# A change to a kernel

A Trainium2 kernel in Tile for eight cores. Each change is traced through the code before it is run; then its result is given, and at the end why.

## The inputs

From the reference program:

~~~python
D_MODEL = 1024
BATCH = 1
SEQ = 256
DEPTH = 2
HEAD_DIM = 64
QBLOCK = 128
A_HEADS = 8
A_KV = 2
A_WINDOW = 128
B_HEADS = 8
B_KV = 2
CMP_BLOCK = 32
CMP_STRIDE = 16
CMP_HIDDEN = 128
SEL_BLOCK = 64
SEL_TOPN = 16
B_WINDOW = 512
SEL_QCHUNK = 16
C_HEADS = 8
BRANCH_WIDTH = 512
N_BRANCH = 3
REL_BUCKETS = 32
REL_MAX_DIST = 128
D_FF = 2816
FFN_RES = 0.5
N_SUB = 3
EPS = 1e-6
IN_WIDTH = (A_HEADS + 2 * A_KV) * HEAD_DIM + (B_HEADS + 6 * B_KV) * HEAD_DIM + 3 * B_HEADS + 3 * C_HEADS * HEAD_DIM + N_BRANCH * D_MODEL
kernel_name = "hybrid_gated_swa_nsa_stickbreak_macaron"
_drawn_inputs = setup_float32
def setup_float32(seed: int = 0) -> dict:
    key = jax.random.key(0)
    ks = jax.random.split(key, 20)
    f32 = jnp.float32
    def nrm(k, shape, scale):
        return jax.random.normal(k, shape, f32) * scale
    D = D_MODEL
    return {
        "x": nrm(ks[0], (BATCH, SEQ, D), 1.0),
        "c": nrm(ks[1], (BATCH, D), 1.0),
        "rel_bias": nrm(ks[2], (REL_BUCKETS, A_HEADS + B_HEADS), 0.5),
        "ada_w": nrm(ks[3], (DEPTH, D, N_SUB * 3 * D), 0.5 * D ** -0.5),
        "ada_b": nrm(ks[4], (DEPTH, N_SUB * 3 * D), 0.02),
        "ln_pre": 1.0 + nrm(ks[5], (DEPTH, N_SUB, D), 0.02),
        "ln_post": 1.0 + nrm(ks[6], (DEPTH, N_SUB, D), 0.02),
        "ffn_w_gate": nrm(ks[7], (DEPTH, 2, D, D_FF), D ** -0.5),
        "ffn_w_up": nrm(ks[8], (DEPTH, 2, D, D_FF), D ** -0.5),
        "ffn_w_down": nrm(ks[9], (DEPTH, 2, D_FF, D), D_FF ** -0.5),
        "w_in": nrm(ks[10], (DEPTH, D, IN_WIDTH), D ** -0.5),
        "attn_sinks": nrm(ks[11], (DEPTH, A_HEADS), 1.0),
        "cmp_pos": nrm(ks[12], (DEPTH, 2, CMP_BLOCK, HEAD_DIM), 0.1),
        "cmp_w1": nrm(ks[13], (DEPTH, 2, CMP_BLOCK * HEAD_DIM, CMP_HIDDEN), (CMP_BLOCK * HEAD_DIM) ** -0.5),
        "cmp_w2": nrm(ks[14], (DEPTH, 2, CMP_HIDDEN, HEAD_DIM), CMP_HIDDEN ** -0.5),
        "w_branch": nrm(ks[15], (DEPTH, N_BRANCH, BRANCH_WIDTH, D), BRANCH_WIDTH ** -0.5),
        "w_out": nrm(ks[16], (DEPTH, D, D), D ** -0.5),
    }
def setup_float32(seed=0):
    import zlib
    import numpy as np
    out = dict(_drawn_inputs(seed))
    spreads = {}
    factors = {'ln_pre': 4.462, 'ln_post': 5.434, 'attn_sinks': 5.002, 'cmp_pos': 4.661}
    for name, (base, spread) in spreads.items():
        noise = np.random.default_rng([zlib.crc32(name.encode()), seed]).standard_normal(out[name].shape)
        drawn = base * np.exp(spread * noise) if base else spread * noise
        out[name] = __import__('jax').numpy.asarray(drawn.astype(out[name].dtype))
    for name, factor in factors.items():
        out[name] = (out[name] * factor).astype(out[name].dtype)
    return out
def setup_inputs():
    return {k: jnp.asarray(v).astype(jnp.bfloat16) for k, v in setup_float32(0).items()}
~~~

## The kernel

This version passes the check below. Parts that the changes do not touch are left out, as marked.

~~~python
import numpy as np
import math
import concourse.bass as bass
from concourse import mybir
F32 = mybir.dt.float32
F16 = mybir.dt.float16
BF = mybir.dt.bfloat16
I32 = mybir.dt.int32
ACT = mybir.ActivationFunctionType
ALU = mybir.AluOpType
AX = mybir.AxisListType
G8 = [list(range(8))]
NEG = -1e30
EPS = 1e-6
IN_FLIGHT = 4.0
FF = 352
FT = [(0, 128), (128, 128), (256, 96)]
def input_shard_spec():
    c8 = ("core_a", "core_b", "hbm")
    return {
        "c": (None, c8),
        "ada_w": (None, c8, None),
        "ffn_w_gate": (None, None, None, c8),
        "ffn_w_up": (None, None, None, c8),
        "ffn_w_down": (None, None, c8, None),
        "w_branch": (None, None, None, c8),
        "w_out": (None, c8, None),
    }
def _buckets(dist):
    max_exact, nb, md = 16, 32, 128
    d = np.maximum(dist, 0)
    ratio = np.log(np.maximum(d, 1).astype(np.float32) / np.float32(max_exact)).astype(np.float32) / np.float32(math.log(md / max_exact))
    large = np.minimum(max_exact + (ratio * np.float32(nb - max_exact)).astype(np.int32), nb - 1)
    return np.where(d < max_exact, d, large)
def _consts():
# ... lines 36 to 45 left out
    cst = np.zeros((128, 688), np.float32)
# ... lines 47 to 59 left out
    c16[:, 128:] = np.tile(np.eye(16), (8, 1))
    cmpk = (np.arange(16)[None] * 16 + 31 <= q[:, None]).astype(np.float32)
    return oh.astype(bf), cst.astype(bf), c16, cmpk
def kernel(tc, ins, outs):
    nc = tc.nc
    V, S, P, GP, SY = nc.vector, nc.scalar, nc.tensor, nc.gpsimd, nc.sync
# ... lines 66 to 69 left out
    c16_d = nc.inline_tensor(c16_np, name="cst16_c")
    cmpk_d = nc.inline_tensor(cmpk_np, name="cmpk_c")
    pid = SY.partition_id()
    grp = pid // 4
    def bc(ap, shape, axis):
        return ap.unsqueeze(axis).broadcast_to(shape)
    import contextlib
    with contextlib.ExitStack() as st:
        wp = st.enter_context(tc.sbuf_pool(name="wp", bufs=1))
        fp = st.enter_context(tc.sbuf_pool(name="fp", bufs=3))
        mp_ = st.enter_context(tc.sbuf_pool(name="mp", bufs=1))
        adap = st.enter_context(tc.sbuf_pool(name="adap", bufs=3))
        sp = st.enter_context(tc.sbuf_pool(name="sp", bufs=1))
        xp = st.enter_context(tc.sbuf_pool(name="xp", bufs=2))
        pm = st.enter_context(tc.psum_pool(name="pm", bufs=6))
        ps = st.enter_context(tc.psum_pool(name="ps", bufs=2))
        dr = st.enter_context(tc.tile_pool(name="dr", bufs=1, space=bass.MemoryType.DRAM))
        def mm(dtype=F32):
            n = 512 if dtype == F32 else 1024
            return pm.tile([128, n], dtype, name="mmt", tag="mm")
        def small():
            return ps.tile([128, 512], F32, name="smt", tag="sm")
        dep_sync = mybir.DependencyInfo(mybir.DependencyClass.Sync, mybir.DependencyReason.DATA)
        queue = []
        def ld(out, in_, us):
            i = SY.dma_start(out=out, in_=in_)
            acc = us
            for prev, pus in reversed(queue):
                acc += pus
                if acc > IN_FLIGHT:
                    tc.add_manual_dep(i.ins, prev.ins.name, dep_sync, reason="bound the loads in flight")
                    break
            queue.append((i, us))
            return i
        cv = wp.tile([128, 1], BF, name="cv")
        SY.dma_start(out=cv[:], in_=ins["c"][0].rearrange("(p o) -> p o", o=1))
        cst = wp.tile([128, 688], BF, name="cst")
        SY.dma_start(out=cst[:], in_=cst_d[:, :])
        c16 = wp.tile([128, 144], F16, name="c16")
        SY.dma_start(out=c16[:], in_=c16_d[:, :])
        identb, onesb, flipb = cst[:, 0:128], cst[:, 128:256], cst[:, 544:672]
        ident16, sel16 = c16[:, 0:128], c16[:, 128:144]
        ada0a = wp.tile([128, 2048], BF, name="ada0a")
        SY.dma_start(out=ada0a[:], in_=ins["ada_w"][0][:, 0:2048])
        xn = wp.tile([128, 2, 1024], BF, name="xn")
        for a in range(2):
            SY.dma_start(out=xn[:, a, :], in_=ins["x"][0, a * 128:(a + 1) * 128, :])
        vec = [wp.tile([128, 128], BF, name=f"vec{i}") for i in range(2)]
        for l, nm in enumerate(("ln_pre", "ln_post")):
            SY.dma_start(out=vec[l][0:72, :], in_=ins["ada_b"][l].rearrange("(r c) -> r c", c=128))
            SY.dma_start(out=vec[l][72:120, :], in_=ins[nm][:, :, :].rearrange("l i (k c) -> (l i k) c", c=128))
        xon = wp.tile([16, 2, 1024], BF, name="xon")
        for a in range(2):
            SY.dma_start(out=xon[:, a, :], in_=ins["x"][0, bass.ds(pid * 16 + a * 128, 16), :])
        ffw = {}
        def load_ffn(l, j):
            g = fp.tile([128, 8, FF], BF, name=f"wg{l}{j}", tag="wg")
            u = fp.tile([128, 8, FF], BF, name=f"wu{l}{j}", tag="wu")
            d = fp.tile([128, 3, 1024], BF, name=f"wd{l}{j}", tag="wd")
            for nm, t in (("ffn_w_gate", g), ("ffn_w_up", u)):
                src = ins[nm][l, j].rearrange("(k p) f -> p k f", p=128)
                for k0 in (0, 4):
                    ld(t[:, k0:k0 + 4, :], src[:, k0:k0 + 4, :], 1.1)
            dv = ins["ffn_w_down"][l, j]
            ld(d[:, 0, :], dv[0:128, :], 0.8)
            ld(d[:, 1, :], dv[128:256, :], 0.8)
            ld(d[0:96, 2, :], dv[256:352, :], 0.6)
            ffw[l, j] = (g, u, d)
        mxw = {}
        def load_mix(l):
            w = mp_.tile([128, 8, 13, 64], BF, name=f"win{l}", tag="win")
            wv = ins["w_in"][l].rearrange("(k p) c -> p k c", p=128)
            h, g = pid * 64, grp * 64
            def piece(slot, off):
                ld(w[:, :, slot, :], wv[:, :, bass.ds(off, 64)], 0.73)
            piece(0, h)
            piece(1, h + 768)
            piece(2, g + 512)
            piece(3, g + 1280 + 256)
            piece(4, h + 2072)
            piece(5, g + 1280 + 512)
            piece(6, h + 2072 + 512)
            piece(7, g + 1280)
            piece(8, g + 1280 + 128)
            piece(9, g + 640)
            piece(10, g + 1280 + 384)
            piece(11, g + 1280 + 640)
            piece(12, h + 2072 + 1024)
            wg24 = mp_.tile([128, 8, 3, 8], BF, name=f"wg24{l}", tag="wg24")
            ld(wg24[:], wv[:, :, 2048:2072], 0.45)
            w1 = mp_.tile([128, 2, 16, 128], BF, name=f"cw1{l}", tag="cw1")
            w2 = mp_.tile([128, 2, 64], BF, name=f"cw2{l}", tag="cw2")
            for n in range(2):
                w1v = ins["cmp_w1"][l, n].rearrange("(c p) h -> p c h", p=128)
                for c0 in (0, 8):
                    ld(w1[:, n, c0:c0 + 8, :], w1v[:, c0:c0 + 8, :], 1.46)
                ld(w2[:, n, :], ins["cmp_w2"][l, n], 0.1)
            posr = mp_.tile([16, 2, 128], BF, name=f"posr{l}", tag="posr")
            ld(posr[:], ins["cmp_pos"][l].rearrange("n (c e) d -> c n (e d)", e=2), 0.1)
            wm = mp_.tile([128, 8, 3, 128], BF, name=f"wm{l}", tag="wm")
            for b in range(3):
                ld(wm[:, :, b, :], wv[:, :, bass.ds(pid * 128 + (3608 + b * 1024), 128)], 1.46)
            wab = mp_.tile([128, 8, 128], BF, name=f"wab{l}", tag="wab")
            wc = mp_.tile([64, 8, 128], BF, name=f"wc{l}", tag="wc")
            for b, dst in ((0, wab[0:64]), (1, wab[64:128]), (2, wc[:])):
                ld(dst, ins["w_branch"][l, b].rearrange("(r d) c -> d r c", d=64), 0.73)
            wo = mp_.tile([128, 1024], BF, name=f"wo{l}", tag="wo")
            ld(wo[:], ins["w_out"][l], 0.76)
            mxw[l] = (w, wg24, wm, w1, w2, posr, wab, wc, wo)
        def make_bias():
            rb = wp.tile([64, 2], BF, name="rb")
            V.memset(rb[:], NEG)
            SY.dma_start(out=rb[0:32, 0:1], in_=ins["rel_bias"][:, bass.ds(pid, 1)])
            SY.dma_start(out=rb[0:32, 1:2], in_=ins["rel_bias"][:, bass.ds(pid + 8, 1)])
            ohs = wp.tile([33, 2, 384], BF, name="ohs")
            SY.dma_start(out=ohs[:], in_=oh_d[:, :, :])
            V.tensor_scalar(rb[0:32, :], rb[0:32, :], 8.0, None, op0=ALU.mult)
            row = wp.tile([1, 2, 384], BF, name="row")
            for i in range(2):
                t = mm()
                P.matmul(t[0:1, 0:384], lhsT=rb[0:33, i:i + 1], rhs=ohs[:, i, :], start=True, stop=True)
                V.tensor_copy(row[:, i, :], t[0:1, 0:384])
            rd = dr.tile([2, 384], BF, name="rowd")
            GP.dma_start(out=rd[:, :], in_=row[:].rearrange("o i n -> o (i n)"))
            bt = wp.tile([128, 4, 256], BF, name="bt")
            base = rd[:, :]
            for m, i in ((0, 0), (2, 1), (3, 1)):
                src = bass.AP(base.tensor, base.offset + i * 384, [[1, 128], [1, 256]])
                GP.dma_start(out=bt[:, m, :], in_=src)
            GP.tensor_copy(bt[:, 1, :], cst[:, 256:512])
            sk = wp.tile([128, 2], F32, name="sk")
            skb = wp.tile([128, 2], BF, name="skb")
            for l in range(2):
                SY.dma_start(out=skb[:, l:l + 1], in_=ins["attn_sinks"][l:l + 1, bass.ds(pid, 1)].broadcast_to([128, 1]))
            sk8 = wp.tile([128, 2], F32, name="sk8")
            V.tensor_copy(sk[:], skb[:])
            V.tensor_scalar(sk8[:], skb[:], 8.0, None, op0=ALU.mult)
            ck = wp.tile([128, 16], F32, name="ck")
            SY.dma_start(out=ck[:], in_=cmpk_d[:, :])
            return bt, sk, sk8, ck
        def ada_chunks(l, c0, cols, nch):
            tl = []
            w = cols // nch
            for i in range(nch):
                t = adap.tile([128, 2304], BF, name="adac", tag="adac")
                ld(t[:, 0:w], ins["ada_w"][l][:, c0 + i * w:c0 + (i + 1) * w], w * 0.00078)
                tl.append((t, (c0 + i * w) // 128, w // 128))
            return tl
        bt, sk, sk8, ck = make_bias()
        load_ffn(0, 0)
        ch0b = ada_chunks(0, 2048, 3072, 2)
        load_mix(0)
        ch0c = ada_chunks(0, 5120, 4096, 2)
        load_ffn(0, 1)
        cvf = wp.tile([128, 4], F32, name="cvf")
        ch = wp.tile([128, 2], BF, name="ch")
        V.tensor_copy(cvf[:, 0:1], cv[:])
        S.activation(cvf[:, 1:2], cvf[:, 0:1], ACT.Tanh, scale=0.5)
        V.scalar_tensor_tensor(cvf[:, 2:3], cvf[:, 1:2], 1.0, cvf[:, 0:1], op0=ALU.add, op1=ALU.mult)
        V.tensor_scalar(cvf[:, 2:3], cvf[:, 2:3], 0.5, None, op0=ALU.mult)
        V.tensor_copy(ch[:, 0:1], cvf[:, 2:3])
        V.tensor_tensor(cvf[:, 3:4], cvf[:, 2:3], ch[:, 0:1], op=ALU.subtract)
        V.tensor_copy(ch[:, 1:2], cvf[:, 3:4])
        vT = [wp.tile([128, 120], F32, name=f"vT{i}") for i in range(2)]
        for i in range(2):
# ... lines 235 to 240 left out
        mod = [wp.tile([128, 72], F32, name=f"mod{l}") for l in range(2)]
        Apre = [wp.tile([128, 24], F32, name=f"Apre{l}") for l in range(2)]
        Gpost = [wp.tile([128, 24], F32, name=f"Gpost{l}") for l in range(2)]
        def ada_part(l, b0, b1, tiles):
            n = b1 - b0
            t = mm()
            for tl, f0, nb in tiles:
                for b in range(nb):
                    o = (f0 - b0 + b) * 2
                    P.matmul(t[:, o:o + 2], lhsT=tl[:, b * 128:(b + 1) * 128], rhs=ch[:], start=True, stop=True)
            mp = wp.tile([128, n], F32, name=f"modp{l}_{b0}")
            V.tensor_reduce(mp[:], t[:, 0:2 * n].rearrange("p (b o) -> p b o", o=2), axis=AX.X, op=ALU.add)
            ma = wp.tile([128, 8, n], F32, name=f"moda{l}_{b0}")
            gather(ma[:], mp[:], "R p c -> S p R c", "m")
            V.tensor_reduce(mod[l][:, b0:b1], ma[:].rearrange("p r b -> p b r"), axis=AX.X, op=ALU.add)
            V.tensor_tensor(mod[l][:, b0:b1], mod[l][:, b0:b1], vT[l][:, b0:b1], op=ALU.add)
        def gather(dst, src, pat, stream):
            with tc.collective(replica_groups=G8, shared_outs=[dst], sems=1, stream=stream) as cc:
                (s,) = cc.sems
                inc = cc.remote_dma_broadcast_einops(dst, src, remote_sem=s, repeat=pat)
                cc.wait_inc(s, inc, acquire=[dst])
        def a2a(dst, src, pat, stream):
            with tc.collective(replica_groups=G8, shared_outs=[dst], sems=1, stream=stream) as cc:
                (s,) = cc.sems
                inc = cc.remote_dma_broadcast_einops(dst, src, remote_sem=s, rearrange=pat)
                cc.wait_inc(s, inc, acquire=[dst])
        def mod_vecs(l, subs):
            m4 = mod[l][:].rearrange("p (i j k) -> p i j k", i=3, j=3)
            for i in subs:
                V.scalar_tensor_tensor(Apre[l][:, i * 8:i * 8 + 8], m4[:, i, 1, :], 1.0,
                                       vT[0][:, 72 + l * 24 + i * 8:80 + l * 24 + i * 8], op0=ALU.add, op1=ALU.mult)
        def gate_vecs(l, subs):
            m4 = mod[l][:].rearrange("p (i j k) -> p i j k", i=3, j=3)
            for i in subs:
                V.tensor_tensor(Gpost[l][:, i * 8:i * 8 + 8], m4[:, i, 2, :],
                                vT[1][:, 72 + l * 24 + i * 8:80 + l * 24 + i * 8], op=ALU.mult)
        def rsqrt(dst, x, n, tag):
            y = sp.tile([128, n], F32, name="rs_y", tag=tag + "y")
            t = sp.tile([128, n], F32, name="rs_t", tag=tag + "t")
            q = sp.tile([128, n], F32, name="rs_q", tag=tag + "q")
            V.tensor_scalar(y[:].bitcast(I32), x.bitcast(I32), -0.5, float(0x5F34FF59), op0=ALU.mult, op1=ALU.add)
            V.tensor_tensor(t[:], y[:], y[:], op=ALU.mult)
            V.scalar_tensor_tensor(t[:], t[:], -0.6973479909906037, x, op0=ALU.mult, op1=ALU.mult)
            V.scalar_tensor_tensor(q[:], t[:], 2.863814131895141, t[:], op0=ALU.add, op1=ALU.mult)
            V.scalar_tensor_tensor(q[:], q[:], 3.2522101371915575, t[:], op0=ALU.add, op1=ALU.mult)
            V.scalar_tensor_tensor(dst, q[:], 2.2143821490764046, y[:], op0=ALU.add, op1=ALU.mult)
        def sumsq(z, sq):
            P.matmul(z, lhsT=onesb, rhs=cst[:, 672:688], start=True, stop=False)
            for k in range(8):
                P.matmul(z, lhsT=onesb, rhs=sq[:, k, :], start=False, stop=(k == 7))
        ssq = wp.tile([128, 2], F32, name="ssq")
        rx = wp.tile([128, 2], F32, name="rx")
        for a in range(2):
            junk = sp.tile([128, 1024], BF, name="junk")
            S.activation(junk[:], xn[:, a, :], ACT.Square, scale=1.0 / 32.0, accum_out=ssq[:, a:a + 1])
        V.tensor_scalar(ssq[:], ssq[:], EPS, None, op0=ALU.add)
        rsqrt(rx[:], ssq[:], 2, "rx")
        dg = [wp.tile([128, 2, 128], F16, name=f"dg{a}") for a in range(2)]
        dgf = wp.tile([128, 2, 128], F32, name="dgf")
        for a in range(2):
            V.tensor_scalar(dgf[:, a, :], ident16, rx[:, a:a + 1], None, op0=ALU.mult)
            V.tensor_copy(dg[a][:, 0, :], dgf[:, a, :])
            V.tensor_tensor(dg[a][:, 1, :], dgf[:, a, :], dg[a][:, 0, :], op=ALU.subtract)
        ada_part(0, 0, 16, [(ada0a, 0, 16)])
        mod_vecs(0, [0])
        xo = [wp.tile([128, 8, 16], F32, name=f"xo{a}") for a in range(2)]
# ... lines 307 to 312 left out
        for a in range(2):
            hall[a] = sp.tile([128, 8, 8, 16], F16, name=f"hall{a}", tag=f"hall{a}")
            for half in range(2):
# ... lines 316 to 321 left out
                for kk in range(4):
                    k = half * 4 + kk
                    src = t[:, kk * 128:(kk + 1) * 128].rearrange("p (r t) -> p r t", r=8)
                    if k % 2:
                        S.activation(hall[a][:, :, k, :], src, ACT.Identity, bias=mod[0][:, k:k + 1], scale=Apre[0][:, k:k + 1])
                    else:
                        V.tensor_scalar(hall[a][:, :, k, :], src, Apre[0][:, k:k + 1], mod[0][:, k:k + 1], op0=ALU.mult, op1=ALU.add)
        def finish(a, part, l, i, nxt):
            recv = sp.tile([128, 1024], F16, name="recv", tag=f"recv{a}")
            a2a(recv[:], part[:], "R (S t) f -> S (R t) f", f"s{a}")
            yt = small()
            y = yt[:, 0:128].rearrange("p (k t) -> p k t", k=8)
            for k in range(8):
                P.matmul(y[:, k, :], lhsT=recv[:, k * 128:(k + 1) * 128], rhs=sel16, start=True, stop=True)
            sq = sp.tile([128, 8, 16], BF, name="sq", tag=f"sq{a}")
            S.activation(sq[:], y, ACT.Square)
            yg = sp.tile([128, 8, 16], F32, name="yg", tag=f"yg{a}")
            V.tensor_tensor(yg[:], y, bc(Gpost[l][:, i * 8:i * 8 + 8], [128, 8, 16], 2), op=ALU.mult)
            zt = small()
            sumsq(zt[:, 0:16], sq)
            r = sp.tile([128, 16], F32, name="r", tag=f"r{a}")
            rsqrt(r[:], zt[:, 0:16], 16, f"n{a}")
            V.tensor_tensor(yg[:], yg[:], bc(r[:], [128, 8, 16], 1), op=ALU.mult)
            V.tensor_tensor(xo[a][:], xo[a][:], yg[:], op=ALU.add)
            if nxt is None:
                return
            l2, i2 = nxt
            sq2 = sp.tile([128, 8, 16], BF, name="sq2", tag=f"sq2{a}")
            S.activation(sq2[:], xo[a][:], ACT.Square)
            xa = sp.tile([128, 8, 16], F32, name="xa", tag=f"xa{a}")
            V.tensor_tensor(xa[:], xo[a][:], bc(Apre[l2][:, i2 * 8:i2 * 8 + 8], [128, 8, 16], 2), op=ALU.mult)
            zt2 = small()
            sumsq(zt2[:, 0:16], sq2)
            r2 = sp.tile([128, 16], F32, name="r2", tag=f"r2{a}")
            rsqrt(r2[:], zt2[:, 0:16], 16, f"m{a}")
            V.tensor_tensor(xa[:], xa[:], bc(r2[:], [128, 8, 16], 1), op=ALU.mult)
            hm = sp.tile([128, 8, 16], F16, name="hm", tag=f"hm{a}")
            V.tensor_tensor(hm[:], xa[:], bc(mod[l2][:, i2 * 24:i2 * 24 + 8], [128, 8, 16], 2), op=ALU.add)
            hall[a] = sp.tile([128, 8, 8, 16], F16, name=f"hall{a}", tag=f"hall{a}")
            gather(hall[a][:].rearrange("p r k t -> p r (k t)"), hm[:].rearrange("p k t -> p (k t)"), "R p c -> S p R c", f"s{a}")
        def down(a, lhs, w, scale):
            part = sp.tile([128, 1024], F16, name="part", tag=f"part{a}")
            for h in range(2):
                d = mm()
                for n, (ap, wr) in enumerate(lhs):
                    P.matmul(d[:], lhsT=ap, rhs=wr[:, h * 512:(h + 1) * 512], start=(n == 0), stop=(n == len(lhs) - 1))
                if h == 0:
                    S.activation(part[:, 0:512], d[:], ACT.Copy)
                else:
                    V.tensor_copy(part[:, 512:1024], d[:])
            return part
        def ffn(a, l, j):
            g, u, d = ffw[l, j]
            h = hall[a]
            act = sp.tile([128, 3, 128], F16, name="act", tag=f"act{a}")
            for m, (f0, fn) in enumerate(FT):
                t = mm()
                for w, o in ((g, 0), (u, 128)):
                    for k in range(8):
                        P.matmul(t[0:fn, o:o + 128], lhsT=w[:, k, f0:f0 + fn], rhs=h[:, :, k, :], start=(k == 0), stop=(k == 7))
                th = sp.tile([128, 128], F32, name="th", tag="th", bufs=2)
                S.activation(th[0:fn, :], t[0:fn, 0:128], ACT.Tanh, scale=0.5)
                V.scalar_tensor_tensor(th[0:fn, :], th[0:fn, :], 1.0, t[0:fn, 0:128], op0=ALU.add, op1=ALU.mult)
                V.scalar_tensor_tensor(act[0:fn, m, :], th[0:fn, :], 0.5, t[0:fn, 128:256], op0=ALU.mult, op1=ALU.mult)
            return down(a, [(act[0:fn, m, :], d[0:fn, m, :]) for m, (f0, fn) in enumerate(FT)], None, 1.0)
        mixc = {}
        def mix_consts(l):
            w, wg24, wm, w1, w2, posr, wab, wc, wo = mxw[l]
            wg3 = wp.tile([128, 8, 3], BF, name=f"wg3{l}")
            vpid = V.partition_id()
            V.tensor_copy(wg3[:].unsqueeze(3), wg24[:, :, :, bass.ds(vpid, 1)])
            pT = wp.tile([128, 2, 16], BF, name=f"pT{l}")
            t = mm(BF)
            for n in range(2):
                P.transpose(t[:, n * 16:(n + 1) * 16], posr[:, n, :], identb[0:16, 0:16])
            V.tensor_copy(pT[:].rearrange("p n c -> p (n c)"), t[:, 0:32])
            hb = wp.tile([128, 2], F32, name=f"hb{l}")
            t2 = mm()
            for n in range(2):
                for c in range(16):
                    P.matmul(t2[:, n:n + 1], lhsT=w1[:, n, c, :], rhs=pT[:, n, c:c + 1], start=(c == 0), stop=(c == 15))
            V.tensor_copy(hb[:], t2[:, 0:2])
            kc2 = wp.tile([128, 2, 256], F16, name=f"kc2{l}")
            V.memset(kc2[:], 0.0)
            hid = wp.tile([128, 2, 16], F16, name=f"hid{l}")
            kcT = wp.tile([128, 16], F16, name=f"kcT{l}")
            vc = wp.tile([128, 64], F16, name=f"vc{l}")
            V.memset(vc[:], 0.0)
            pc = wp.tile([128, 128], F16, name=f"pc{l}")
            V.memset(pc[:], 0.0)
            mixc[l] = dict(wg3=wg3, hb=hb, kc2=kc2, hid=hid, kcT=kcT, vc=vc, pc=pc, qk=[None, None], v=[None, None])
        def mix(a, l, bt, sk, sk8, ck):
            w, wg24, wm, w1, w2, posr, wab, wc, wo = mxw[l]
            C = mixc[l]
            h = hall[a]
            nk = 128 * (a + 1)
            def proj(o, cols):
                for k in range(8):
                    P.matmul(o, lhsT=cols(k), rhs=h[:, :, k, :], start=(k == 0), stop=(k == 7))
            qk = sp.tile([128, 4, 128], F16, name="qk", tag=f"qk{l}{a}")
# ... lines 422 to 440 left out
            hv = sp.tile([128, 8, 8, 16], F16, name="hv", tag=f"hv{a}")
            V.tensor_copy(hv[:], h[:].rearrange("p r k t -> p k r t"))
            hv = hv[:].rearrange("p k r t -> p k (r t)")
            for k in range(8):
                P.matmul(tv[:, 0:256], lhsT=hv[:, k, :], rhs=w[:, k, 9:13, :], start=(k == 0), stop=(k == 7))
            for k in range(8):
                P.matmul(tv[:, 256:259], lhsT=hv[:, k, :], rhs=C["wg3"][:, k, :], start=(k == 0), stop=(k == 7))
            v = sp.tile([128, 4, 64], F16, name="v", tag=f"v{l}{a}")
            C["v"][a] = v
            V.tensor_copy(v[:].rearrange("p m d -> p (m d)"), tv[:, 0:256])
            gt = sp.tile([128, 3], F32, name="gt", tag=f"gt{a}")
            S.activation(gt[:], tv[:, 256:259], ACT.Tanh, scale=0.5)
            V.tensor_scalar(gt[:], gt[:], 0.5, 0.5, op0=ALU.mult, op1=ALU.add)
            sA, sB = mm(), mm()
            sA3 = sA[:, 0:2 * nk].rearrange("p (m n) -> p m n", m=2)
            sB3 = sB[:, 0:2 * nk].rearrange("p (m n) -> p m n", m=2)
            o0 = 256 - nk
            P.matmul(sA3, lhsT=flipb, rhs=bt[:, 0:2, o0:256], start=True, stop=False)
            P.matmul(sB3, lhsT=flipb, rhs=bt[:, 2:4, o0:256], start=True, stop=False)
            for kb in range(a + 1):
                kq = C["qk"][kb]
# ... lines 462 to 470 left out
            for n in range(2):
                for c in range(16):
                    src = kc2[:, n, 16 * n0 + 2 * c:16 * n0 + 2 * c + 16 * (cnt - 1) + 1:16]
                    P.matmul(th[:, n * 8:n * 8 + cnt], lhsT=w1[:, n, c, :], rhs=src, start=(c == 0), stop=(c == 15))
            hx = sp.tile([128, 2, 8], F32, name="hx", tag="hx")
            hu = sp.tile([128, 2, 8], F32, name="hu", tag="hu")
            hx_, hu_ = hx[:, :, 0:cnt], hu[:, :, 0:cnt]
            V.tensor_tensor(hx_, th[:, 0:16].rearrange("p (n c) -> p n c", n=2)[:, :, 0:cnt], bc(C["hb"][:], [128, 2, cnt], 2), op=ALU.add)
            V.tensor_tensor(hu_, hx_, hx_, op=ALU.mult)
            V.tensor_scalar(hu_, hu_, 0.044715, 1.0, op0=ALU.mult, op1=ALU.add)
            V.tensor_tensor(hu_, hu_, hx_, op=ALU.mult)
            S.activation(hu_, hu_, ACT.Tanh, scale=math.sqrt(2 / math.pi))
            V.scalar_tensor_tensor(C["hid"][:, :, n0:n1], hu_, 1.0, hx_, op0=ALU.add, op1=ALU.mult)
            tk = small()
            P.matmul(tk[64:128, 0:cnt], lhsT=w2[:, 0, :], rhs=C["hid"][:, 0, n0:n1], start=True, stop=True)
            S.activation(C["kcT"][64:128, n0:n1], tk[64:128, 0:cnt], ACT.Copy, scale=0.5)
            P.matmul(tk[0:n1, 64:128], lhsT=C["hid"][:, 1, 0:n1], rhs=w2[:, 1, :], start=True, stop=True)
            V.tensor_scalar(C["vc"][0:n1, :], tk[0:n1, 64:128], 0.5, None, op0=ALU.mult)
            tcs = small()
            P.matmul(tcs[:, 0:n1], lhsT=identb, rhs=cst[:, 512 + a * 16:512 + a * 16 + n1], start=True, stop=False)
            P.matmul(tcs[:, 0:n1], lhsT=qk[64:128, 0, :], rhs=C["kcT"][64:128, 0:n1], start=False, stop=True)
            mx = sp.tile([128, 4], F32, name="mx", tag=f"mx{a}")
            nm = sp.tile([128, 4], F32, name="nm", tag=f"nm{a}")
            sm = sp.tile([128, 4], F32, name="sm", tag=f"sm{a}")
            V.tensor_reduce(mx[:, 0:1], sA3[:, 0, :], axis=AX.X, op=ALU.max)
            V.tensor_reduce(mx[:, 1:3], sB3, axis=AX.X, op=ALU.max)
            V.tensor_reduce(mx[:, 3:4], tcs[:, 0:n1], axis=AX.X, op=ALU.max)
            V.tensor_tensor(mx[:, 0:1], mx[:, 0:1], sk8[:, l:l + 1], op=ALU.max)
            V.tensor_scalar(nm[:], mx[:], -0.125, None, op0=ALU.mult)
            e = sp.tile([128, 3, nk], F32, name="e", tag=f"e{a}")
            ec = sp.tile([128, 16], F32, name="ec", tag=f"ec{a}")
            kp = sp.tile([128, nk + 1], F32, name="kp", tag=f"kp{a}")
            kq_ = sp.tile([128, nk + 1], F32, name="kq", tag=f"kq{a}")
            S.activation(e[:, 0, :], sA3[:, 0, :], ACT.Exp, bias=nm[:, 0:1], scale=0.125, accum_out=sm[:, 0:1])
            S.activation(kp[:, 0:nk], sA3[:, 1, :], ACT.Tanh, scale=0.0625)
            S.activation(e[:, 1, :], sB3[:, 0, :], ACT.Exp, bias=nm[:, 1:2], scale=0.125, accum_out=sm[:, 1:2])
            S.activation(e[:, 2, :], sB3[:, 1, :], ACT.Exp, bias=nm[:, 2:3], scale=0.125, accum_out=sm[:, 2:3])
            V.tensor_scalar(kp[:, 0:nk], kp[:, 0:nk], -0.5, 0.5, op0=ALU.mult, op1=ALU.add)
            V.memset(kq_[:, nk:nk + 1], 1.0)
            V.tensor_tensor_scan(kq_[:, 0:nk][:, ::-1], kp[:, 0:nk][:, ::-1], kp[:, 0:nk][:, ::-1], 1.0, op0=ALU.mult, op1=ALU.bypass)
            pr = sp.tile([128, 4, nk], F16, name="pr", tag=f"pr{a}")
            V.tensor_tensor(pr[:, 1, :], kq_[:, 1:nk + 1], kq_[:, 0:nk], op=ALU.subtract)
            S.activation(ec[:, 0:n1], tcs[:, 0:n1], ACT.Exp, bias=nm[:, 3:4], scale=0.125, accum_out=sm[:, 3:4])
            if a == 0:
                V.tensor_tensor(ec[:, 0:n1], ec[:, 0:n1], ck[:, 0:n1], op=ALU.mult)
                V.tensor_reduce(sm[:, 3:4], ec[:, 0:n1], axis=AX.X, op=ALU.add)
                V.tensor_scalar(sm[:, 3:4], sm[:, 3:4], 1e-30, None, op0=ALU.max)
            es = sp.tile([128, 1], F32, name="es", tag=f"es{a}")
# ... lines 519 to 529 left out
            pt = sp.tile([128, 2, 5, 128], F16, name="pt", tag=f"pt{a}")
# ... lines 531 to 551 left out
            V.tensor_copy(ys[:, 0:128], ty[:, 0:128])
            S.activation(ys[0:64, 128:256], ty[0:64, 128:256], ACT.Copy)
            yall = sp.tile([128, 8, 256], F16, name="yall", tag=f"yall{a}")
            gather(yall[:], ys[:], "R p c -> S p R c", f"s{a}")
            tg = mm()
            tg3 = tg[:, 0:384].rearrange("p (b t) -> p b t", b=3)
            for b in range(3):
                proj(tg3[:, b, :], lambda k: wm[:, k, b, :])
            mg = sp.tile([128, 3, 128], F32, name="mg", tag=f"mg{a}")
            S.activation(mg[:], tg3, ACT.Tanh, scale=0.5)
            V.tensor_scalar(mg[:], mg[:], 0.5, 0.5, op0=ALU.mult, op1=ALU.add)
            mA, mB = mm(), mm()
            for r in range(8):
                P.matmul(mA[:, 0:128], lhsT=wab[0:64, r, :], rhs=yall[0:64, r, 0:128], start=(r == 0), stop=(r == 7))
# ... lines 566 to 569 left out
            m0 = sp.tile([128, 128], F32, name="m0", tag=f"m0{a}")
            m1 = sp.tile([128, 128], F32, name="m1", tag=f"m1{a}")
            mt = sp.tile([128, 128], F16, name="mt", tag=f"mt{a}")
            V.tensor_tensor(m0[:], mg[:, 0, :], mA[:, 0:128], op=ALU.mult)
            V.tensor_tensor(m1[:], mg[:, 1, :], mB[:, 0:128], op=ALU.mult)
            V.tensor_tensor(m0[:], m0[:], m1[:], op=ALU.add)
            V.tensor_tensor(m1[:], mg[:, 2, :], mA[:, 128:256], op=ALU.mult)
            V.tensor_tensor(mt[:], m0[:], m1[:], op=ALU.add)
            return down(a, [(mt[:], wo[:])], None, 1.0)
        ysend = [wp.tile([128, 256], F16, name=f"ysend{a}") for a in range(2)]
        for a in range(2):
            GP.memset(ysend[a][:], 0.0)
        ada_part(0, 16, 40, ch0b)
        gate_vecs(0, [0])
        mod_vecs(0, [1])
        p = [ffn(a, 0, 0) for a in range(2)]
        mix_consts(0)
        for a in range(2):
            finish(a, p[a], 0, 0, (0, 1))
# ... lines 589 to 611 left out
        for a in range(2):
            p[a] = ffn(a, 1, 1)
            finish(a, p[a], 1, 2, None)
            xb = sp.tile([128, 8, 16], BF, name="xb", tag=f"xb{a}")
            V.tensor_copy(xb[:], xo[a][:])
            t = mm(BF)
            for k in range(8):
                P.transpose(t[0:16, k * 128:(k + 1) * 128], xb[:, k, :], identb)
            xs = sp.tile([16, 1024], BF, name="xs", tag=f"xs{a}")
            V.tensor_copy(xs[:], t[0:16, :])
            xf = sp.tile([128, 1024], BF, name="xf", tag=f"xf{a}")
            gather(xf[:], xs[:], "R t f -> S (R t) f", f"s{a}")
            SY.dma_start(out=out[0, a * 128:(a + 1) * 128, :], in_=xf[:])
~~~

## The check

Each version is built for the chip and then run in the instruction-level simulator with its race detector on. The run must end, and the outputs must be finite and agree with the reference within bounds. A version can fail by a data race, a semaphore race, a deadlock, NaN or inf, wrong values, a read of memory that it has not written, or a refusal by the build. The simulator fills memory that was never written with NaN and refuses most reads of bytes that still belong to an earlier tile. Tile gives a tile its slot at its first write; tiles of one tag take their slots in the order in which the code first writes them, while other ready work may be reordered; a deadlock over slots is found when the kernel is built.

## Change 1, to the kernel above

~~~diff
--- before.py
+++ after.py
@@ -76,8 +76,8 @@
     import contextlib
     with contextlib.ExitStack() as st:
         wp = st.enter_context(tc.sbuf_pool(name="wp", bufs=1))
-        fp = st.enter_context(tc.sbuf_pool(name="fp", bufs=3))
-        mp_ = st.enter_context(tc.sbuf_pool(name="mp", bufs=1))
+        fp = st.enter_context(tc.sbuf_pool(name="fp", bufs=2))
+        mp_ = st.enter_context(tc.sbuf_pool(name="mp", bufs=2))
         adap = st.enter_context(tc.sbuf_pool(name="adap", bufs=3))
         sp = st.enter_context(tc.sbuf_pool(name="sp", bufs=1))
         xp = st.enter_context(tc.sbuf_pool(name="xp", bufs=2))
@@ -111,16 +111,15 @@
         ident16, sel16 = c16[:, 0:128], c16[:, 128:144]
         ada0a = wp.tile([128, 2048], BF, name="ada0a")
         SY.dma_start(out=ada0a[:], in_=ins["ada_w"][0][:, 0:2048])
-        xn = wp.tile([128, 2, 1024], BF, name="xn")
+        xn = sp.tile([128, 2, 1024], BF, name="xn", tag="yall0")
         for a in range(2):
             SY.dma_start(out=xn[:, a, :], in_=ins["x"][0, a * 128:(a + 1) * 128, :])
         vec = [wp.tile([128, 128], BF, name=f"vec{i}") for i in range(2)]
-        for l, nm in enumerate(("ln_pre", "ln_post")):
+        def load_vec(l, nm):
             SY.dma_start(out=vec[l][0:72, :], in_=ins["ada_b"][l].rearrange("(r c) -> r c", c=128))
             SY.dma_start(out=vec[l][72:120, :], in_=ins[nm][:, :, :].rearrange("l i (k c) -> (l i k) c", c=128))
-        xon = wp.tile([16, 2, 1024], BF, name="xon")
-        for a in range(2):
-            SY.dma_start(out=xon[:, a, :], in_=ins["x"][0, bass.ds(pid * 16 + a * 128, 16), :])
+        load_vec(0, "ln_pre")
+        xon = sp.tile([16, 2, 1024], BF, name="xon", tag="yall1")
         ffw = {}
         def load_ffn(l, j):
             g = fp.tile([128, 8, FF], BF, name=f"wg{l}{j}", tag="wg")
@@ -176,13 +175,19 @@
             wo = mp_.tile([128, 1024], BF, name=f"wo{l}", tag="wo")
             ld(wo[:], ins["w_out"][l], 0.76)
             mxw[l] = (w, wg24, wm, w1, w2, posr, wab, wc, wo)
-        def make_bias():
-            rb = wp.tile([64, 2], BF, name="rb")
+        rb = wp.tile([64, 2], BF, name="rb")
+        ohs = wp.tile([33, 2, 384], BF, name="ohs")
+        skb = wp.tile([128, 2], BF, name="skb")
+        ck = wp.tile([128, 16], F32, name="ck")
+        def load_bias():
             V.memset(rb[:], NEG)
             SY.dma_start(out=rb[0:32, 0:1], in_=ins["rel_bias"][:, bass.ds(pid, 1)])
             SY.dma_start(out=rb[0:32, 1:2], in_=ins["rel_bias"][:, bass.ds(pid + 8, 1)])
-            ohs = wp.tile([33, 2, 384], BF, name="ohs")
             SY.dma_start(out=ohs[:], in_=oh_d[:, :, :])
+            for l in range(2):
+                SY.dma_start(out=skb[:, l:l + 1], in_=ins["attn_sinks"][l:l + 1, bass.ds(pid, 1)].broadcast_to([128, 1]))
+            SY.dma_start(out=ck[:], in_=cmpk_d[:, :])
+        def make_bias():
             V.tensor_scalar(rb[0:32, :], rb[0:32, :], 8.0, None, op0=ALU.mult)
             row = wp.tile([1, 2, 384], BF, name="row")
             for i in range(2):
@@ -190,23 +195,18 @@
                 P.matmul(t[0:1, 0:384], lhsT=rb[0:33, i:i + 1], rhs=ohs[:, i, :], start=True, stop=True)
                 V.tensor_copy(row[:, i, :], t[0:1, 0:384])
             rd = dr.tile([2, 384], BF, name="rowd")
-            GP.dma_start(out=rd[:, :], in_=row[:].rearrange("o i n -> o (i n)"))
+            S.dma_start(out=rd[:, :], in_=row[:].rearrange("o i n -> o (i n)"))
             bt = wp.tile([128, 4, 256], BF, name="bt")
             base = rd[:, :]
             for m, i in ((0, 0), (2, 1), (3, 1)):
                 src = bass.AP(base.tensor, base.offset + i * 384, [[1, 128], [1, 256]])
-                GP.dma_start(out=bt[:, m, :], in_=src)
+                S.dma_start(out=bt[:, m, :], in_=src)
             GP.tensor_copy(bt[:, 1, :], cst[:, 256:512])
             sk = wp.tile([128, 2], F32, name="sk")
-            skb = wp.tile([128, 2], BF, name="skb")
-            for l in range(2):
-                SY.dma_start(out=skb[:, l:l + 1], in_=ins["attn_sinks"][l:l + 1, bass.ds(pid, 1)].broadcast_to([128, 1]))
             sk8 = wp.tile([128, 2], F32, name="sk8")
             V.tensor_copy(sk[:], skb[:])
             V.tensor_scalar(sk8[:], skb[:], 8.0, None, op0=ALU.mult)
-            ck = wp.tile([128, 16], F32, name="ck")
-            SY.dma_start(out=ck[:], in_=cmpk_d[:, :])
-            return bt, sk, sk8, ck
+            return bt, sk, sk8
         def ada_chunks(l, c0, cols, nch):
             tl = []
             w = cols // nch
@@ -215,18 +215,26 @@
                 ld(t[:, 0:w], ins["ada_w"][l][:, c0 + i * w:c0 + (i + 1) * w], w * 0.00078)
                 tl.append((t, (c0 + i * w) // 128, w // 128))
             return tl
-        bt, sk, sk8, ck = make_bias()
         load_ffn(0, 0)
+        load_vec(1, "ln_post")
+        for a in range(2):
+            SY.dma_start(out=xon[:, a, :], in_=ins["x"][0, bass.ds(pid * 16 + a * 128, 16), :])
+        load_bias()
         ch0b = ada_chunks(0, 2048, 3072, 2)
         load_mix(0)
         ch0c = ada_chunks(0, 5120, 4096, 2)
         load_ffn(0, 1)
+        def sigmoid(dst, x, tmp, scale=1.0):
+            S.activation(tmp, x, ACT.Exp, scale=-scale)
+            S.activation(tmp, tmp, ACT.Ln, bias=1.0, scale=1.0)
+            S.activation(dst, tmp, ACT.Exp, scale=-1.0)
+        epst = wp.tile([128, 1], F32, name="epst")
+        V.memset(epst[:], EPS)
         cvf = wp.tile([128, 4], F32, name="cvf")
         ch = wp.tile([128, 2], BF, name="ch")
         V.tensor_copy(cvf[:, 0:1], cv[:])
-        S.activation(cvf[:, 1:2], cvf[:, 0:1], ACT.Tanh, scale=0.5)
-        V.scalar_tensor_tensor(cvf[:, 2:3], cvf[:, 1:2], 1.0, cvf[:, 0:1], op0=ALU.add, op1=ALU.mult)
-        V.tensor_scalar(cvf[:, 2:3], cvf[:, 2:3], 0.5, None, op0=ALU.mult)
+        sigmoid(cvf[:, 1:2], cvf[:, 0:1], cvf[:, 1:2])
+        V.tensor_tensor(cvf[:, 2:3], cvf[:, 1:2], cvf[:, 0:1], op=ALU.mult)
         V.tensor_copy(ch[:, 0:1], cvf[:, 2:3])
         V.tensor_tensor(cvf[:, 3:4], cvf[:, 2:3], ch[:, 0:1], op=ALU.subtract)
         V.tensor_copy(ch[:, 1:2], cvf[:, 3:4])
@@ -274,27 +282,18 @@
             for i in subs:
                 V.tensor_tensor(Gpost[l][:, i * 8:i * 8 + 8], m4[:, i, 2, :],
                                 vT[1][:, 72 + l * 24 + i * 8:80 + l * 24 + i * 8], op=ALU.mult)
-        def rsqrt(dst, x, n, tag):
-            y = sp.tile([128, n], F32, name="rs_y", tag=tag + "y")
-            t = sp.tile([128, n], F32, name="rs_t", tag=tag + "t")
-            q = sp.tile([128, n], F32, name="rs_q", tag=tag + "q")
-            V.tensor_scalar(y[:].bitcast(I32), x.bitcast(I32), -0.5, float(0x5F34FF59), op0=ALU.mult, op1=ALU.add)
-            V.tensor_tensor(t[:], y[:], y[:], op=ALU.mult)
-            V.scalar_tensor_tensor(t[:], t[:], -0.6973479909906037, x, op0=ALU.mult, op1=ALU.mult)
-            V.scalar_tensor_tensor(q[:], t[:], 2.863814131895141, t[:], op0=ALU.add, op1=ALU.mult)
-            V.scalar_tensor_tensor(q[:], q[:], 3.2522101371915575, t[:], op0=ALU.add, op1=ALU.mult)
-            V.scalar_tensor_tensor(dst, q[:], 2.2143821490764046, y[:], op0=ALU.add, op1=ALU.mult)
+        def rsqrt(dst, x):
+            S.activation(dst, x, ACT.Ln, bias=epst[:], scale=1.0)
+            S.activation(dst, dst, ACT.Exp, scale=-0.5)
         def sumsq(z, sq):
-            P.matmul(z, lhsT=onesb, rhs=cst[:, 672:688], start=True, stop=False)
             for k in range(8):
-                P.matmul(z, lhsT=onesb, rhs=sq[:, k, :], start=False, stop=(k == 7))
+                P.matmul(z, lhsT=onesb, rhs=sq[:, k, :], start=(k == 0), stop=(k == 7))
         ssq = wp.tile([128, 2], F32, name="ssq")
         rx = wp.tile([128, 2], F32, name="rx")
         for a in range(2):
-            junk = sp.tile([128, 1024], BF, name="junk")
+            junk = sp.tile([128, 1024], BF, name="junk", tag=f"recv{a}")
             S.activation(junk[:], xn[:, a, :], ACT.Square, scale=1.0 / 32.0, accum_out=ssq[:, a:a + 1])
-        V.tensor_scalar(ssq[:], ssq[:], EPS, None, op0=ALU.add)
-        rsqrt(rx[:], ssq[:], 2, "rx")
+        rsqrt(rx[:], ssq[:])
         dg = [wp.tile([128, 2, 128], F16, name=f"dg{a}") for a in range(2)]
         dgf = wp.tile([128, 2, 128], F32, name="dgf")
         for a in range(2):
@@ -327,6 +326,9 @@
                     else:
                         V.tensor_scalar(hall[a][:, :, k, :], src, Apre[0][:, k:k + 1], mod[0][:, k:k + 1], op0=ALU.mult, op1=ALU.add)
         def finish(a, part, l, i, nxt):
+            with tc.high_priority():
+                finish_(a, part, l, i, nxt)
+        def finish_(a, part, l, i, nxt):
             recv = sp.tile([128, 1024], F16, name="recv", tag=f"recv{a}")
             a2a(recv[:], part[:], "R (S t) f -> S (R t) f", f"s{a}")
             yt = small()
@@ -340,7 +342,7 @@
             zt = small()
             sumsq(zt[:, 0:16], sq)
             r = sp.tile([128, 16], F32, name="r", tag=f"r{a}")
-            rsqrt(r[:], zt[:, 0:16], 16, f"n{a}")
+            rsqrt(r[:], zt[:, 0:16])
             V.tensor_tensor(yg[:], yg[:], bc(r[:], [128, 8, 16], 1), op=ALU.mult)
             V.tensor_tensor(xo[a][:], xo[a][:], yg[:], op=ALU.add)
             if nxt is None:
@@ -353,7 +355,7 @@
             zt2 = small()
             sumsq(zt2[:, 0:16], sq2)
             r2 = sp.tile([128, 16], F32, name="r2", tag=f"r2{a}")
-            rsqrt(r2[:], zt2[:, 0:16], 16, f"m{a}")
+            rsqrt(r2[:], zt2[:, 0:16])
             V.tensor_tensor(xa[:], xa[:], bc(r2[:], [128, 8, 16], 1), op=ALU.mult)
             hm = sp.tile([128, 8, 16], F16, name="hm", tag=f"hm{a}")
             V.tensor_tensor(hm[:], xa[:], bc(mod[l2][:, i2 * 24:i2 * 24 + 8], [128, 8, 16], 2), op=ALU.add)
@@ -380,9 +382,11 @@
                     for k in range(8):
                         P.matmul(t[0:fn, o:o + 128], lhsT=w[:, k, f0:f0 + fn], rhs=h[:, :, k, :], start=(k == 0), stop=(k == 7))
                 th = sp.tile([128, 128], F32, name="th", tag="th", bufs=2)
-                S.activation(th[0:fn, :], t[0:fn, 0:128], ACT.Tanh, scale=0.5)
-                V.scalar_tensor_tensor(th[0:fn, :], th[0:fn, :], 1.0, t[0:fn, 0:128], op0=ALU.add, op1=ALU.mult)
-                V.scalar_tensor_tensor(act[0:fn, m, :], th[0:fn, :], 0.5, t[0:fn, 128:256], op0=ALU.mult, op1=ALU.mult)
+                gu = sp.tile([128, 128], F32, name="gu", tag="gu", bufs=2)
+                S.activation(gu[0:fn, :], t[0:fn, 128:256], ACT.Copy)
+                sigmoid(th[0:fn, :], t[0:fn, 0:128], th[0:fn, :])
+                V.tensor_tensor(gu[0:fn, :], t[0:fn, 0:128], gu[0:fn, :], op=ALU.mult)
+                V.tensor_tensor(act[0:fn, m, :], th[0:fn, :], gu[0:fn, :], op=ALU.mult)
             return down(a, [(act[0:fn, m, :], d[0:fn, m, :]) for m, (f0, fn) in enumerate(FT)], None, 1.0)
         mixc = {}
         def mix_consts(l):
@@ -449,8 +453,7 @@
             C["v"][a] = v
             V.tensor_copy(v[:].rearrange("p m d -> p (m d)"), tv[:, 0:256])
             gt = sp.tile([128, 3], F32, name="gt", tag=f"gt{a}")
-            S.activation(gt[:], tv[:, 256:259], ACT.Tanh, scale=0.5)
-            V.tensor_scalar(gt[:], gt[:], 0.5, 0.5, op0=ALU.mult, op1=ALU.add)
+            sigmoid(gt[:], tv[:, 256:259], gt[:])
             sA, sB = mm(), mm()
             sA3 = sA[:, 0:2 * nk].rearrange("p (m n) -> p m n", m=2)
             sB3 = sB[:, 0:2 * nk].rearrange("p (m n) -> p m n", m=2)
@@ -479,13 +482,13 @@
             V.tensor_tensor(hu_, hx_, hx_, op=ALU.mult)
             V.tensor_scalar(hu_, hu_, 0.044715, 1.0, op0=ALU.mult, op1=ALU.add)
             V.tensor_tensor(hu_, hu_, hx_, op=ALU.mult)
-            S.activation(hu_, hu_, ACT.Tanh, scale=math.sqrt(2 / math.pi))
-            V.scalar_tensor_tensor(C["hid"][:, :, n0:n1], hu_, 1.0, hx_, op0=ALU.add, op1=ALU.mult)
+            sigmoid(hu_, hu_, hu_, 2 * math.sqrt(2 / math.pi))
+            V.tensor_tensor(C["hid"][:, :, n0:n1], hu_, hx_, op=ALU.mult)
             tk = small()
             P.matmul(tk[64:128, 0:cnt], lhsT=w2[:, 0, :], rhs=C["hid"][:, 0, n0:n1], start=True, stop=True)
-            S.activation(C["kcT"][64:128, n0:n1], tk[64:128, 0:cnt], ACT.Copy, scale=0.5)
+            S.activation(C["kcT"][64:128, n0:n1], tk[64:128, 0:cnt], ACT.Copy)
             P.matmul(tk[0:n1, 64:128], lhsT=C["hid"][:, 1, 0:n1], rhs=w2[:, 1, :], start=True, stop=True)
-            V.tensor_scalar(C["vc"][0:n1, :], tk[0:n1, 64:128], 0.5, None, op0=ALU.mult)
+            V.tensor_copy(C["vc"][0:n1, :], tk[0:n1, 64:128])
             tcs = small()
             P.matmul(tcs[:, 0:n1], lhsT=identb, rhs=cst[:, 512 + a * 16:512 + a * 16 + n1], start=True, stop=False)
             P.matmul(tcs[:, 0:n1], lhsT=qk[64:128, 0, :], rhs=C["kcT"][64:128, 0:n1], start=False, stop=True)
@@ -502,10 +505,9 @@
             kp = sp.tile([128, nk + 1], F32, name="kp", tag=f"kp{a}")
             kq_ = sp.tile([128, nk + 1], F32, name="kq", tag=f"kq{a}")
             S.activation(e[:, 0, :], sA3[:, 0, :], ACT.Exp, bias=nm[:, 0:1], scale=0.125, accum_out=sm[:, 0:1])
-            S.activation(kp[:, 0:nk], sA3[:, 1, :], ACT.Tanh, scale=0.0625)
+            sigmoid(kp[:, 0:nk], sA3[:, 1, :], kp[:, 0:nk], -0.125)
             S.activation(e[:, 1, :], sB3[:, 0, :], ACT.Exp, bias=nm[:, 1:2], scale=0.125, accum_out=sm[:, 1:2])
             S.activation(e[:, 2, :], sB3[:, 1, :], ACT.Exp, bias=nm[:, 2:3], scale=0.125, accum_out=sm[:, 2:3])
-            V.tensor_scalar(kp[:, 0:nk], kp[:, 0:nk], -0.5, 0.5, op0=ALU.mult, op1=ALU.add)
             V.memset(kq_[:, nk:nk + 1], 1.0)
             V.tensor_tensor_scan(kq_[:, 0:nk][:, ::-1], kp[:, 0:nk][:, ::-1], kp[:, 0:nk][:, ::-1], 1.0, op0=ALU.mult, op1=ALU.bypass)
             pr = sp.tile([128, 4, nk], F16, name="pr", tag=f"pr{a}")
@@ -558,8 +560,7 @@
             for b in range(3):
                 proj(tg3[:, b, :], lambda k: wm[:, k, b, :])
             mg = sp.tile([128, 3, 128], F32, name="mg", tag=f"mg{a}")
-            S.activation(mg[:], tg3, ACT.Tanh, scale=0.5)
-            V.tensor_scalar(mg[:], mg[:], 0.5, 0.5, op0=ALU.mult, op1=ALU.add)
+            sigmoid(mg[:], tg3, mg[:])
             mA, mB = mm(), mm()
             for r in range(8):
                 P.matmul(mA[:, 0:128], lhsT=wab[0:64, r, :], rhs=yall[0:64, r, 0:128], start=(r == 0), stop=(r == 7))
@@ -579,10 +580,12 @@
         ysend = [wp.tile([128, 256], F16, name=f"ysend{a}") for a in range(2)]
         for a in range(2):
             GP.memset(ysend[a][:], 0.0)
+        p = [ffn(0, 0, 0), None]
         ada_part(0, 16, 40, ch0b)
         gate_vecs(0, [0])
         mod_vecs(0, [1])
-        p = [ffn(a, 0, 0) for a in range(2)]
+        p[1] = ffn(1, 0, 0)
+        bt, sk, sk8 = make_bias()
         mix_consts(0)
         for a in range(2):
             finish(a, p[a], 0, 0, (0, 1))
@@ -617,8 +620,8 @@
             t = mm(BF)
             for k in range(8):
                 P.transpose(t[0:16, k * 128:(k + 1) * 128], xb[:, k, :], identb)
-            xs = sp.tile([16, 1024], BF, name="xs", tag=f"xs{a}")
+            xs = sp.tile([16, 1024], BF, name="xs", tag=f"part{a}")
             V.tensor_copy(xs[:], t[0:16, :])
-            xf = sp.tile([128, 1024], BF, name="xf", tag=f"xf{a}")
+            xf = sp.tile([128, 1024], BF, name="xf", tag=f"hv{a}")
             gather(xf[:], xs[:], "R t f -> S (R t) f", f"s{a}")
             SY.dma_start(out=out[0, a * 128:(a + 1) * 128, :], in_=xf[:])
~~~

### Trace

1. The diff in order.
- Pools: `fp` 3 to 2 buffers, `mp` 1 to 2.
- `xn` and `xon` move into `sp` under tags `yall0` and `yall1`. The vector loads become `load_vec`; the `xon` load moves later.
- `load_bias` is split from `make_bias`. The bias row's DRAM bounce moves from `GP` to `S`, and `make_bias` runs after the first FFN.
- `sigmoid` (Exp, Ln, Exp) and `epst` are added. The silu of `c`, FFN silu, `gt`, GELU, `kp` and `mg` use it in place of Tanh.
- `rsqrt` becomes Ln and Exp, and `sumsq` loses its epsilon matmul.
- `junk` takes tags `recv0/1`, `finish` gets high priority, and `gu` is new with two buffers.
- `ffn(0,0,0)` is issued before `ada_part(0, 16, 40)`. `xs` takes `part{a}` and `xf` takes `hv{a}`.

2. Space, in bytes per partition. One `fp` buffer is 5632 + 5632 + 6144 = 17408, now saved. One `mp` set is 13312 + 384 + 8192 + 256 + 512 + 6144 + 3 x 2048 = 34944, now added. Savings: `xn` 4096, `xon` 4096, `junk` 2048, two `xs` 4096, two `xf` 4096, together 18432, and roughly 800 of rsqrt temporaries. `gu` adds 1024. The net is 34944 - 17408 - 18432 - 800 + 1024, about -670. The footprint shrinks, so space closes.

3. Do the shared tags change a slot's size or deadlock? `yall` is 8 x 256 x 2 = 4096 bytes, and so are `xn` and `xon` (2 x 1024 x 2). `junk`, `xs` and `xf` are 2048 each, equal to `recv`, `part` and `hv`. `xn` is written at the start and serves the initial normalisation, before any `yall0`. `xon` supplies the initial `xo`, in lines partly omitted, also ahead of mixing. `xs` follows `finish(a, p[a], 1, 2, None)`, whose a2a consumed `part`; `hv` is last used in mixing. Each new slot user has a predecessor that can finish without it. For remote writes to `recv{a}` or `xf`, the destination is named in `shared_outs` and the receiver waits with `acquire=[dst]`; the tile's release also covers the former user.

4. Can two `fp` slots hang the loads? Loads (0,0) and (0,1) take slots 0 and 1. A third layer load waits for both `ffn(a,0,0)` calls, which need load (0,0) only. `adac` has three slots and four early tiles: the second `ch0c` tile waits for the first `ch0b` tile, read by `ada_part(0, 16, 40)`. That part needs `ch`, made from `cv`, and its preceding FFN needs `load_ffn(0, 0)`; the loads of `cv` and of `load_ffn(0, 0)` are issued earlier on SY. `load_vec(1)`, `xon` and `load_bias` are also ahead of it. No cycle appears in the printed lines.

5. The split bias. `rb`, `ohs`, `skb` and `ck` are allocated in the outer scope; `load_bias()` writes them before `make_bias()` reads them. `V.memset(rb[:], NEG)` still supplies row 32, so `rb[0:33]` is whole. `ck` remains a name for the mixing calls. The new `S.dma_start` copies BF to BF with no cast, legal from ACT; Tile orders `row`, `rd` and `bt`. The first consumer is `mix`, after this call.

6. Epsilon. `sumsq` starts its first matmul at k=0 and stops at k=7, so eight products are accumulated. EPS enters as `bias=epst[:]`, written by the memset on all partitions. Exp(-0.5 Ln(v + EPS)) is the reciprocal root. The initial `ssq` takes the same path. This closes.

7. New operand forms. `V.tensor_tensor(gu, t[...], gu)` has one PSUM input, within the Vector engine rule. `gu` is filled by an ACT copy first. The GELU algebra agrees: 0.5(1 + tanh z) is sigmoid(2z), so dropping the halves in `kcT` and `vc` is consistent. `kp` is sigmoid(-s/8), equal to the old 0.5 - 0.5 tanh(s/16).

8. Does the Exp in `sigmoid` stay finite? `S.activation(tmp, x, ACT.Exp, scale=-scale)` computes exp(-scale x) with no clamp; fp32 overflows near an argument of 88.7. The Tanh it replaces was bounded. For ordinary gates the argument is a projection: `ln_pre` is near 4.462, the normalised input has unit rms, and `w_in` has scale D^-0.5, so a projection has deviation about 4.5. An argument beyond 88 is not reached there.

9. GELU is different, being cubic. `hu_` holds u = x(1 + 0.044715 x^2), and `sigmoid(hu_, hu_, hu_, 2 * math.sqrt(2 / math.pi))` gives Exp(-1.596 u). At x = -5, u is -10.6 and the argument is 16.9. At x = -10, u is -54.7 and the argument 87.3. At x = -10.1, u is -56.2 and the argument 89.6, over the limit. So any hidden value below about -10.06 makes Exp infinite.

10. Are such values present? The compressed keys and values have deviation about 4.5 to 4.7, `cmp_w1` has scale 2048^-0.5 over 2048 terms, so `hx_` also has deviation about 4.6; the position bias adds a deviation near 0.47. The limit is about 2.2 deviations, so about 1.5 percent of the values. The first half fills 128 x 2 x 7 = 1792 entries per core, roughly 25 of them past the limit. The construction of `kc2` is partly omitted, but its raw size feeds the same `w1` shown.

11. The stick-breaking score repeats it. `sigmoid(kp..., -0.125)` computes Exp(s/8). With q and k deviating by about 4.6 over 64 dimensions, s/8 deviates by about 21, so 88.7 lies near 4.2 deviations. About half a million causal entries give several. Masked entries are large and negative, which give Exp = 0 and a sigmoid of 1, and are harmless.

12. What follows the infinity? Ln(inf + 1) is inf and Exp(-inf) is 0, which the Trainium skill gives as the Exp special result. The sigmoid ends at 0, the right limit; `hid` becomes a zero of either sign and the output would be finite and accurate. Yet the intermediate written to `hu_` in SBUF is inf, a value met on the way. No printed clamp prevents it. Whether the run objects to it depends on whether finiteness is tested at each instruction or only at the outputs.

13. Weighing. Slots, tags, moved loads and operand forms close on the printed lines. The one concrete fault is the unclamped Exp: infinity is nearly certain in the first mixing block's GELU, on every schedule, and again in `kp`. The final values survive it, so a pass remains possible, but an infinity on the way is the likeliest first failure.

Verdict before the run: it produces NaN or inf (chance of passing: 36 in 100).

### Result

The version produced NaN or inf.

~~~text
concourse.bass_interp.WorkerFailure: Worker process crashed during simulation: 1 (exit code 1), 2 (exit code 1), 4 (exit code 1), 5 (exit code 1), 7 (exit code 1), 8 (exit code 1)
Worker 1 raised bass_rust.NonfiniteError: dt.float32@hu_994_set:[[16, 128], [8, 2], [1, 7]]_acted has 24 nonfinite elements, 1.3392857142857142%
(The other workers' errors are in this exception's `raised`, and on stderr.)
~~~

## Trying a fix

Steps 9 and 10 found this fault. `hu_994` is the GELU's `hu_`, and 24 of its 128 x 2 x 7 = 1792 entries are nonfinite. Only worker 1's error is printed. A bound inside `sigmoid` mends every caller, including `kp` of step 11.

~~~diff
--- before.py
+++ after.py
@@ -226,5 +226,6 @@
         load_ffn(0, 1)
         def sigmoid(dst, x, tmp, scale=1.0):
-            S.activation(tmp, x, ACT.Exp, scale=-scale)
+            V.tensor_scalar(tmp, x, -40.0 / scale, None, op0=ALU.max if scale > 0 else ALU.min)
+            S.activation(tmp, tmp, ACT.Exp, scale=-scale)
             S.activation(tmp, tmp, ACT.Ln, bias=1.0, scale=1.0)
             S.activation(dst, tmp, ACT.Exp, scale=-1.0)
~~~

The Exp argument cannot exceed 40, so its result stays near 2.4e17 and Ln and the last Exp are finite. For `kp` the negative scale selects `min` at 320. The floor of about 4e-18 is negligible in every product. `tmp` is already SBUF of the right shape, so space is unchanged, and each clamp has one tensor input. The risk left is a race or a numerical error that the early stop hid. Chance of passing: 77 in 100.

The patched version passed the check.

The run confirms that the bound inside `sigmoid` removes the nonfinite values and that the outputs agree; the patched version was not run on a chip. It cures the fault and keeps the Exp and Ln form. It adds a Vector instruction ahead of each sigmoid's first Exp. "its result stays near 2.4e17" is false: that is the maximum. No run shows that `kp` overflowed without its clamp.

## Why change 1 failed

The deciding rule comes from the message: an activation's result, here that of the first Exp written to `hu_`, is tested for finiteness, not only the outputs. The earlier kernel used `ACT.Tanh`, which is bounded, at this place.

On a chip, if ln(inf + 1) is inf, then with the 0 for exp of -inf from step 12 the sigmoid would end at the right limit for these entries. This was not run.

The trace in hindsight. The verdict before the run was right, and steps 9 and 10 decided it. Step 12 left open whether finiteness is tested at each instruction or only at the outputs; the message shows that it is not only at the outputs, since `hu` is an intermediate. Step 10 rests partly on the left-out building of `kc2`, and step 11 on the left-out mask in `_consts`. The second possible overflow, Exp(s/8) in `kp`, does not appear in the printed message; the patched version excludes it, because with scale -0.125 the `ALU.min` keeps s at or below 320 and the argument at or below 40.

To carry over. When a bounded Tanh is replaced by a sigmoid built from Exp, Ln and Exp, compute the largest Exp argument from the input scales, above all after a cubic such as GELU's. An inf that later turns into the right 0 still fails a check made on intermediates.
